# A change to a kernel

A Trainium2 kernel in raw Bass. Each change is traced through the code before it is run; then its result is given, and at the end why.

## The inputs

From the reference program:

~~~python
D_MODEL = 2048
BATCH = 1
SEQ = 256
DEPTH = 1
N_MIXERS = 3
PLE_DIM = 256
NORM_EPS = 1e-6
NEG_INF = -1e30
TINY = 1e-30
Q_BLOCK = 128
N_BUCKETS = 32
BUCKET_MAX_DIST = 2048
N_BIAS_HEADS = 16
LRU_WIDTH = D_MODEL
LRU_BLOCKS = 8
LRU_BLOCK_W = LRU_WIDTH // LRU_BLOCKS
CONV_W = 4
LRU_C = 8.0
DIL_PATTERNS = ((128, 1), (512, 4), (2048, 16))
N_DIL = len(DIL_PATTERNS)
DIL_HEADS = 16
DIL_HEAD_DIM = 64
DIL_WIDTH = DIL_HEADS * DIL_HEAD_DIM
DIL_IN_COLS = N_DIL * 3 * DIL_WIDTH + DIL_WIDTH
NSA_HEADS = 16
NSA_KV_GROUPS = 4
NSA_REP = NSA_HEADS // NSA_KV_GROUPS
NSA_HEAD_DIM = 128
NSA_WIDTH = NSA_HEADS * NSA_HEAD_DIM
NSA_KV_WIDTH = NSA_KV_GROUPS * NSA_HEAD_DIM
CMP_BLOCK = 32
CMP_STRIDE = 16
CMP_HIDDEN = 512
SEL_BLOCK = 64
SEL_TOPK = 16
WIN = 512
SEL_QCHUNK = 16
FORCE_BONUS = 1e4
NSA_SPLITS = (NSA_WIDTH,) + (NSA_KV_WIDTH,) * 6 + (3 * NSA_HEADS, NSA_WIDTH)
NSA_IN_COLS = sum(NSA_SPLITS)
N_BRANCHES = 3
POOL_WINDOWS = (2, 4, 8, 16)
N_POOL_GROUPS = 4
def setup_inputs(seed=0):
    out = dict(first_inputs(seed))
    for name, value in second_inputs(seed + 1).items():
        if name != "x":
            out[name + "_2"] = value
    return out
def setup_inputs(seed=0):
    import zlib
    import numpy as np
    out = dict(_drawn_inputs(seed))
    spreads = {}
    factors = {'a_b_r': 32.078, 'a_b_i': 8.0, 'pool_scale_2': 3.157, 'rel_bias_2': 2.752}
    for name, (base, spread) in spreads.items():
        noise = np.random.default_rng([zlib.crc32(name.encode()), seed]).standard_normal(out[name].shape)
        drawn = base * np.exp(spread * noise) if base else spread * noise
        out[name] = jnp.asarray(drawn.astype(out[name].dtype))
    for name, factor in factors.items():
        out[name] = (out[name] * factor).astype(out[name].dtype)
    return out
~~~

## The kernel

This version passes the check below. Parts that the changes do not touch are left out, as marked.

~~~python
from contextlib import ExitStack
import numpy as np
import concourse.bass as bass
from concourse import mybir
F32 = mybir.dt.float32
F32R = mybir.dt.float32r
BF16 = mybir.dt.bfloat16
ALU = mybir.AluOpType
ACT = mybir.ActivationFunctionType
AX_X = mybir.AxisListType.X
P = 128
T = 256
D = 2048
KT = D // P
EPS = 1e-6
CONV_W = 4
LRU_C = 8.0
PLE = 256
POOL_WINDOWS = (2, 4, 8, 16)
PAD_POOL = 16
HALF = D // 2
CONV2_W = 3
HEADS = 8
HD = 128
KV_HEADS = 2
GROUP = HEADS // KV_HEADS
IDX_HEADS = 16
# ... lines 28 to 32 left out
MLP = 4 * D
TOK_TILES = T // P
REV = P - 1 + T
MASKED = -1e38
TAKEN = -3e38
UNSELECTED = -1e30
WCOLS = 1024
CHUNK = 512
N_STAGE = 4
N_SPLIT = 4
AHEAD = N_SPLIT - 1
# ... lines 44 to 50 stand in the diff
VEC_COLS = 0
for _name, _n in VEC_SIZES:
    VEC[_name] = (VEC_COLS, _n)
    VEC_COLS += _n
CST = {"ident": (0, P), "flip": (P, P), "twice": (2 * P, P), "inv_count": (3 * P, 4 * PAD_POOL),
# ... lines 56 to 63 left out
        at = CST["inv_count"][0] + g * PAD_POOL
# ... lines 65 to 75 left out
class Queue:
    def __init__(self, done):
        self.items = []
        self.done = done
        self.count = 0
    def put(self, make, after=(), signal=True):
        if signal:
            self.count += 1
        self.items.append((make, [t for t in after if t is not None], (self.done, 1) if signal else None))
        return (self.done, self.count) if signal else None
    def put_dma(self, make, sem, after=()):
        sem[1] += 16
        self.items.append((make, [t for t in after if t is not None], (sem[0], 16)))
        return (sem[0], sem[1])
    def play(self, engine):
        seen = {}
        for make, after, inc in self.items:
            for sem, value in after:
                if seen.get(sem.name, 0) < value:
                    engine.wait_ge(sem, value)
                    seen[sem.name] = value
# ... lines 97 to 101 left out
class Tile:
    def __init__(self, src, ks, cols, products, needs):
        self.src = src
        self.ks = ks
        self.cols = cols
        self.products = products
# ... lines 108 to 114 stand in the diff
        cursor = [(nc.sbuf_base + 63) // 64 * 64]
        def at(name, shape, dt, offset):
            return nc.alloc_sbuf_tensor_at(name, shape, dt, offset=offset)
        def fixed(name, shape, dt=F32):
            size = int(np.prod(shape[1:])) * (2 if dt == BF16 else 4)
            t = at(name, shape, dt, cursor[0])
            cursor[0] += (size + 63) // 64 * 64
            return t
# ... lines 123 to 129 left out
        cst = fixed("cst", [P, CST_COLS])
        ones = fixed("ones", [P, P])
        ident_b = fixed("ident_b", [P, P], BF16)
# ... lines 133 to 138 stand in the diff
        wi = fixed("wi", [P, TOK_TILES, IDX_HEADS])
        top8 = fixed("top8", [P, 8])
        row_max = fixed("row_max", [P, 2, GROUP])
        row_sum = fixed("row_sum", [P, 2, GROUP])
        dummy = fixed("dummy", [P, 1])
        SPLIT_ACT = 2 * KT * T * 4
        region_a = cursor[0]
        region_b = region_a + SPLIT_ACT
        region_c = region_b + SPLIT_ACT
        def pair(name, kts, offset, offset_lo=None):
            lo_at = offset + kts * T * 4 if offset_lo is None else offset_lo
            return at(name + "_hi", [P, kts, T], F32R, offset), at(name + "_lo", [P, kts, T], F32R, lo_at)
        u1_hi, u1_lo = pair("u1", KT, region_a)
        g_hi, g_lo = pair("g", KT, region_b)
        h_hi, h_lo = pair("h", KT, region_a)
        u2_hi, u2_lo = pair("u2", KT, region_b)
        b_hi, b_lo = pair("b", 2 * HALF // P, region_a)
        mix_hi, mix_lo = pair("mix", KT, region_a)
        u3_hi, u3_lo = pair("u3", KT, region_b)
        hid_hi, hid_lo = pair("hid", MLP // 2 // P, region_a, region_c)
# ... lines 159 to 165 left out
        xc = at("xc", [P, 4, T], F32, o + 2048)
        xc_hi, xc_lo = pair("xc", 4, o + 6144)
# ... lines 168 to 172 left out
        bias = at("bias", [P, HEADS, T], F32, region_c)
# ... lines 174 to 185 left out
        prob = [at(f"prob{i}", [P, 2 * T], F32, o + 10240 + 2048 * i) for i in range(2)]
        relu = [at(f"relu{i}", [P, 2 * T], F32, o + 10240 + 2048 * i) for i in range(2)]
        onehot = at("onehot", [BUCKETS, REV], F32, o + 6144)
# ... lines 189 to 194 stand in the diff
        conv_y = at("conv_y", [P, 4, T], F32, y_base + 4096)
        conv_u = at("conv_u", [P, 4, T], F32, y_base + 8192)
        d_hi = at("d_hi", [P, 4, T], F32R, y_base + 12288)
        acc = [[ctx.enter_context(nc.psum_tensor(f"acc{s}{b}", [P, 2, T], F32)) for b in range(2)] for s in range(2)]
        misc = [ctx.enter_context(nc.psum_tensor(f"misc{i}", [P, 2 * T], F32)) for i in range(4)]
        sp_q = Queue(None)
        scalar = Queue(sem("scalar_done"))
        vector = Queue(sem("vector_done"))
        tensor = Queue(sem("tensor_done"))
        stage_in = [[sem(f"stage_in{i}"), 0] for i in range(N_STAGE)]
        second_half_in = [sem("second_half_in"), 0]
        vec_loaded = [sem("vec_loaded"), 0]
        cst_loaded = [sem("cst_loaded"), 0]
        x_in_sem = [[sem(f"x_in{i}"), 0] for i in range(KT // 2)]
        late_in = [sem("late_in"), 0]
        rev_out = [sem("rev_out"), 0]
        bias_in = [sem("bias_in"), 0]
        out_done = [sem("out_done"), 0]
        def act(out, in_, func, after=(), bias=None, scale=None, accum=None):
            kw = {}
            if bias is not None:
                kw["bias"] = bias
            if scale is not None:
                kw["scale"] = scale
            if accum is not None:
                kw["accum_out"] = accum
            return scalar.put(lambda e: e.activation(out, in_, func, **kw), after)
        def tt(out, a, b, op, after=()):
            return vector.put(lambda e: e.tensor_tensor(out, a, b, op), after)
        def ts(out, a, s1, s2, op0, op1, after=()):
            if s2 is None:
                return vector.put(lambda e: e.tensor_scalar(out, a, s1, None, op0), after)
            return vector.put(lambda e: e.tensor_scalar(out, a, s1, s2, op0, op1), after)
        def stt(out, a, s, b, op0, op1, after=()):
            return vector.put(lambda e: e.scalar_tensor_tensor(out=out, in0=a, scalar=s, in1=b, op0=op0, op1=op1), after)
        def vec_do(make, after=()):
            return vector.put(make, after)
        def mm(out, lhs, rhs, start, stop, after=(), signal=False):
            return tensor.put(lambda e: e.matmul(out, lhs, rhs, start=start, stop=stop, skip_group_check=True),
                              after, signal)
        def v_of(name, i):
            return vec[:, VEC[name][0] + i:VEC[name][0] + i + 1]
        def c_of(name):
            return cst[:, CST[name][0]:CST[name][0] + CST[name][1]]
        def as32(ap):
            return ap.bitcast(F32)
# ... lines 241 to 246 stand in the diff
        split_done = {}
        first_half_split = {}
        half_done = [None]
        now = [0]
        def soon(delay, fn):
            if delay == 0:
                fn()
            else:
                job(now[0] + delay, fn)
        def job(step, fn):
            jobs.setdefault(step, []).append(fn)
# ... lines 258 to 279 left out
        def multiply_tile(n):
            buf = n % N_SPLIT
            tile = tiles[n]
            products = tile.products(w_hi[:, buf, :], w_lo[:, buf, :])
            half = len(products) // 2
# ... lines 285 to 293 stand in the diff
                    token = mm(out_, lhs, rhs, start, stop, after, signal=i == len(products) - 1)
            tile_done.append(token)
        bank_free = [[], []]
        chunk_no = [0]
        def chunk_tiles(s, w, c0, act_hi, act_lo, ready, kts, k0=0):
            got_tiles = []
            per = WCOLS // CHUNK
            for i in range(0, kts, per):
                src = w[i * P:(i + per) * P, c0:c0 + CHUNK].rearrange("(k p) n -> p k n", p=P)
                def products(hi, lo, i=i):
# ... lines 304 to 307 left out
                    for dk, j in order:
                        kt = i + dk
                        c = dk * CHUNK + j * P
                        o_ = acc[s][j // 2][:, j % 2, :]
                        wh, wl = hi[:, c:c + P], lo[:, c:c + P]
                        xh, xl = act_hi[:, k0 + kt, :], act_lo[:, k0 + kt, :]
# ... lines 314 to 322 stand in the diff
            s = chunk_no[0] % 2
            chunk_no[0] += 1
            tiles.extend(chunk_tiles(s, w, c0, act_hi, act_lo, ready, kts, k0))
            job(len(tiles) - 1, lambda: epilogue(s))
# ... lines 327 to 353 left out
        def evacuated(s, tokens):
            bank_free[s] = list(tokens)
        norm = {}
        misc_free = [None] * 4
        tmp_free = [[] for _ in range(4)]
        def flat(ap):
            return ap.rearrange("p k t -> p (k t)")
        def both(rstd):
            return rstd[:, :].unsqueeze(1).broadcast_to([P, 2, T])
        def square_sums(bank, parts, after, first=True, last=True):
            todo = [(part, t_) for part in parts for t_ in range(TOK_TILES)]
            for i, (part, t_) in enumerate(todo):
                t = mm(misc[bank][:, T + t_:T + t_ + 1], part[:, t_ * P:(t_ + 1) * P], ones[:, 0:1],
# ... lines 367 to 390 stand in the diff
        t_ones = vec_do(lambda e: e.memset(ones[:, :], 1.0))
        act(dummy[:, :], ones[:, 0:1], ACT.Copy, [t_ones])
        t_xb_pad = vec_do(lambda e: e.memset(xb[:, :, 0:CONV_W - 1], 0.0))
# ... lines 394 to 418 left out
        decay, neg_decay = sp[:, 2, :], sp[:, 3, :]
        u1_ready = {}
# ... lines 421 to 429 stand in the diff
            if j == 0:
                sq["t"] = vec_do(lambda e: e.tensor_copy(squares[:, :], b[:, :]), [t])
            else:
# ... lines 433 to 445 stand in the diff
            def go(s):
                got = [tt(xb[:, 2 * b:2 * b + 2, CONV_W - 1:], acc[s][b][:, :, :], both(rstd_u), ALU.mult,
                          [tile_done[-1], state["rstd0"], t_xb_pad] + xb_free.get(c - 1, [])) for b in range(2)]
                evacuated(s, got)
                state["xb", c] = got
                if c == 0:
                    plan_conv(0, 1)
            return go
        def plan_conv(c, delay):
            for n in range(4):
# ... lines 456 to 463 stand in the diff
                for j in js:
                    kt = 4 * c + j
                    w_ = v_of("a_conv_w", kt * CONV_W + i)
# ... lines 467 to 474 left out
        def recurrence_gate(buf, w, name, key, n, c):
            def go():
                got = [act(buf[:, j, :], banks[j // 2][:, j % 2, :], ACT.Sigmoid,
                           [tile_done[-1]] + h_ready.get(c - 1, []), bias=v_of(name, 4 * c + j)) for j in range(4)]
                misc_free[n] = misc_free[n + 1] = got[3]
                state[key] = got[3]
                if key == "i":
# ... lines 482 to 488 stand in the diff
                    act(a_buf[:, j, :], r_buf[:, j, :], ACT.Exp, [state["r"], state["decay"]],
                        scale=neg_decay[:, 4 * c + j:4 * c + j + 1])
# ... lines 491 to 516 left out
        y_ready = {}
        def gate_epilogue(c):
            def go(s):
                ys = [y[:, 4 * c + 2 * b:4 * c + 2 * b + 2, :] for b in range(2)]
                got = [tt(ys[b], acc[s][b][:, :, :], both(rstd_u), ALU.mult, [tile_done[-1], state["rstd0"]])
                       for b in range(2)]
# ... lines 523 to 527 left out
            return go
        def gated(n):
# ... lines 530 to 538 stand in the diff
            recurrence_gate(r_buf, a_r, "b_r", "r", 0, c)
            recurrence_gate(i_buf, a_i, "b_i", "i", 2, c)
# ... lines 541 to 548 left out
        def add_squares(src, after, first):
            t = act(tmp[2][:, :], src, ACT.Square, list(after) + tmp_free[2])
            if first:
                sq["t"] = vec_do(lambda e: e.tensor_copy(squares[:, :], tmp[2][:, :]), [t, sq["t"]])
            else:
                sq["t"] = tt(squares[:, :], squares[:, :], tmp[2][:, :], ALU.add, [t, sq["t"]])
            tmp_free[2] = [sq["t"]]
            return t
        def all_squares():
            return [squares[:, 0:T], squares[:, T:2 * T]]
# ... lines 559 to 564 left out
            def go(s):
                got = []
                for b in range(2):
                    y_gained(s, b, c, gain, [tile_done[-1], y_ready.get(KT // 2 - 1)])
                    got.append(add_squares(flat(acc[s][b][:, :, :]), [], c == 0 and b == 0))
                evacuated(s, got)
            return go
        def y_last(gain, then):
            def go(s):
                t_banks = [half_done[0], tile_done[-1]]
                t_sum = square_sums(1, all_squares(), [sq["t"]], True, False)
                for b in range(2):
                    n = 2 + b
                    t = act(tmp[n][:, :], flat(acc[s][b][:, :, :]), ACT.Square, [t_banks[b]] + tmp_free[n])
# ... lines 579 to 585 stand in the diff
                then(t_rstd)
            return go
        def residual_pair(j, t_rstd, after=()):
# ... lines 589 to 598 left out
        def load_p():
            state["p32"] = scalar.put_dma(lambda e: e.dma_start(p32[:, :], p_in), p_in_sem, [tile_done[-1], y_ready[7]])
# ... lines 601 to 609 left out
        p_in_sem = [sem("p_in"), 0]
        pp_ready = {}
# ... lines 612 to 618 stand in the diff
                got = [act(flat(pp[:, 4 * c + 2 * b:4 * c + 2 * b + 2, :]), flat(acc[s][b][:, :, :]), ACT.Copy,
                           [tile_done[-1]]) for b in range(2)]
                evacuated(s, got)
                pp_ready[c] = got[1]
# ... lines 623 to 635 stand in the diff
        def ple_epilogue(c):
            def go(s):
# ... lines 638 to 641 left out
                def finish_x(b):
                    j = 4 * c + 2 * b
                    xs = flat(x[:, j:j + 2, :])
                    t = tt(gs[b], gs[b], flat(pp[:, j:j + 2, :]), ALU.mult, [got[b], pp_ready[c]])
                    t = tt(xs, xs, gs[b], ALU.add, [t])
# ... lines 647 to 653 stand in the diff
                for n, (fn, b) in enumerate(((finish_x, 0), (finish_x, 1), (split_x, 0), (split_x, 1), (square_x, 0),
                                             (square_x, 1))):
                    soon(n + 1, lambda fn=fn, b=b: fn(b))
                if c == 3:
# ... lines 658 to 670 stand in the diff
            state["late"] = scalar.put_dma(lambda e: e.dma_start(ahead[:, :, :], ahead_in), late_in)
        def bias_rev():
# ... lines 673 to 680 left out
        def tail_chunk(epilogue):
# ... lines 682 to 684 left out
            for k0 in range(0, KT, per):
                src = w_tail[:, k0:k0 + per, :]
                def products(hi, lo, k0=k0):
                    got = []
                    for dk in range(per):
                        kt = k0 + dk
                        c = slice(dk * TAIL, (dk + 1) * TAIL)
                        o_ = acc[s][0][0:TAIL, 0, :]
                        xh, xl = u2_hi[:, kt, :], u2_lo[:, kt, :]
# ... lines 694 to 700 stand in the diff
        def tail_epilogue(s):
            kiwi = tmp[3][:, 0:T]
            t = tt(kiwi[0:TAIL, :], acc[s][0][0:TAIL, 0, :], rstd_u[0:TAIL, :], ALU.mult,
                   [tile_done[-1], state["rstd2"]] + tmp_free[3])
# ... lines 705 to 717 left out
        def copy_epilogue(dst, j0, key, scale=1.0):
            def go(s):
                got = [stt(dst[:, j0 + 2 * b:j0 + 2 * b + 2, :], acc[s][b][:, :, :], scale, both(rstd_u), ALU.mult,
                           ALU.mult, [tile_done[-1], state["rstd2"]]) for b in range(2)]
                evacuated(s, got)
                state[key] = got[1]
            return go
        def kv_chunk():
            s = chunk_no[0] % 2
            chunk_no[0] += 1
            for i in range(0, KT, 2):
                src = w_in[i * P:(i + 2) * P, C_KV:C_KV + CHUNK].rearrange("(k p) n -> p k n", p=P)
                def products(hi, lo, i=i):
                    got = []
                    for dk in range(2):
# ... lines 733 to 740 left out
                        for t_ in range(TOK_TILES):
                            c = dk * CHUNK + KV_HEADS * HD
                            o_ = acc[s][1][:, t_, :]
                            tok = slice(t_ * P, (t_ + 1) * P)
                            wh, wl = hi[:, c:c + KV_HEADS * HD], lo[:, c:c + KV_HEADS * HD]
                            got += [(o_, xh[:, tok], wh, kt == 0 and t_ == 0, False), (o_, xl[:, tok], wh, False, False),
# ... lines 747 to 753 stand in the diff
                    t2 = act(v[:, t_, :], acc[s][1][:, t_, :], ACT.Copy, [tile_done[-1], state["rstd2"]],
                             scale=rstd_col[:, t_:t_ + 1])
# ... lines 756 to 828 left out
                tok = tensor.put(lambda e, dst=dst, src=src: e.transpose(dst, src, c_of("ident")),
                                 [unit[n], misc_free[2]], b == 3)
# ... lines 831 to 890 left out
        order = [units[2], units[3], units[0], units[4], units[5], units[1]]
        n_units = len(order)
        GAP = 3
        for n, (t_, hh, nk) in enumerate(order):
# ... lines 895 to 899 left out
        for n, (t_, hh, nk) in enumerate(order):
# ... lines 901 to 910 left out
            def go(s):
                got = [tt(pool_u[:, 2 * b:2 * b + 2, :], acc[s][b][:, :, :], both(rstd_u), ALU.mult,
                          [tile_done[-1], state.get("pool_u_free")]) for b in range(2)]
                evacuated(s, got)
                for g in range(2):
                    soon(3 * g + 1, lambda g=g: window_sums(c, g, got[g]))
                    soon(3 * g + 3, lambda g=g: pool_difference(c, g))
# ... lines 918 to 948 left out
            state["d", c, g] = t
        def pool_out_chunk(c):
# ... lines 951 to 957 stand in the diff
                state["d_free"] = tile_done[-1]
                got = []
# ... lines 960 to 1034 left out
        mix = {}
# ... lines 1036 to 1047 left out
        def up_chunk(n, c, hi, lo, k0, ready):
            def go(s):
                got = []
                for b in range(2):
# ... lines 1052 to 1056 left out
                                      [tile_done[-1], mix["gates"], mix["y_free"]]))
                        continue
                    bb = tmp[b]
                    got.append(tt(bb[:, :], flat(acc[s][b][:, :, :]), g, ALU.mult,
                                  [tile_done[-1], mix["gates"]] + tmp_free[b]))
# ... lines 1062 to 1069 stand in the diff
        gate_chunk(0, 0)
        pool_out_chunk(1)
        for c in range(2):
# ... lines 1073 to 1087 left out
        def ready_mix(kt):
            return [mix["mixed", kt // 2]]
        for c in range(3):
# ... lines 1091 to 1119 stand in the diff
            n0 = 2 * (c % 2)
            buf = tmp[n0:n0 + 2]
            def go(s):
# ... lines 1123 to 1125 left out
                                   both(rstd_u), ALU.max, ALU.mult, [tile_done[-1], state["rstd3"]] + tmp_free[n0 + b]))
# ... lines 1127 to 1133 left out
                def lows():
                    for b in range(2):
                        j = 4 * c + 2 * b
                        t = tt(flat(hid_lo[:, j:j + 2, :]), buf[b][:, :], as32(flat(hid_hi[:, j:j + 2, :])),
                               ALU.subtract, [low_of[b]])
                        tmp_free[n0 + b] = [t]
                        hid_ready[j // 2] = t
# ... lines 1141 to 1201 stand in the diff
            load_x(n // 2)
            load_tile(n)
            load_tile(n + 1)
# ... lines 1205 to 1234 left out
def kernel(**inputs):
# ... lines 1236 to 1239 left out
    get = {k_: _np.asarray(v_) for k_, v_ in inputs.items()}
# ... lines 1241 to 1243 left out
    def columns(a):
        return features(a).reshape(P, -1)
# ... lines 1246 to 1252 stand in the diff
    }
    packed = [columns(parts[name]) for name, _ in VEC_SIZES[:-1]]
# ... lines 1255 to 1258 left out
    arrays = {
# ... lines 1260 to 1262 left out
        "ple_proj": get["ple_w_proj"][0], "ple_gate": get["ple_w_gate"][0], "a_in": get["a_w_in"][0],
        "a_r": get["a_w_r"][0], "a_i": get["a_w_i"][0], "a_out": get["a_w_out"][0], "w_in": w_in,
# ... lines 1265 to 1279 stand in the diff
~~~

## The check

Each version is built for the chip and then run in the instruction-level simulator with its race detector on. The run must end, and the outputs must be finite and agree with the reference within bounds. A version can fail by a data race, a semaphore race, a deadlock, NaN or inf, wrong values, a read of memory that it has not written, or a refusal by the build. The simulator fills memory that was never written with NaN and refuses most reads of bytes that still belong to an earlier tile.

## Change 1, to the kernel above

~~~diff
--- before.py
+++ after.py
@@ -44,7 +44,7 @@
 C_POOL, C_UCONV, C_CGATE, C_BGATE, C_Q, C_KV, C_QI, C_KI, C_WI = (
     0, 1024, 2048, 3072, 4096, 5120, 5632, 6656, 6720)
 TAIL = IDX_DIM + IDX_HEADS
-VEC_SIZES = [("norm_pre", KT), ("norm_post", KT), ("gain0", KT), ("gain1", KT), ("gain2", KT), ("gain3", KT),
+VEC_SIZES = [("norm_pre", KT), ("norm_post", KT), ("gain0", KT), ("gain1", KT), ("gain2", KT),
              ("a_conv_w", KT * CONV_W), ("a_conv_b", KT), ("b_r", KT), ("b_i", KT), ("lam", KT),
              ("pool_scale", HALF // P), ("conv_w", HALF // P * CONV2_W), ("b_gate", 3 * KT)]
 VEC = {}
@@ -108,7 +108,7 @@
         self.needs = needs
 def build(nc, x_in, p_in, vec_in, cst_in, ahead_in, onehot_in, table_in, rev_dram,
           ple_proj, ple_gate, a_in, a_r, a_i, a_out, w_in, w_tail, pool_w, w_branch, w_gate, w_out, w_up, w_down,
-          out):
+          gain3_in, out):
     with ExitStack() as ctx:
         def sem(name):
             return ctx.enter_context(nc.semaphore(name))
@@ -133,6 +133,7 @@
         tmp = [fixed(f"tmp{i}", [P, 2 * T]) for i in range(4)]
         rstd_u = fixed("rstd_u", [P, T])
         rstd_col = fixed("rstd_col", [P, TOK_TILES])
+        chunk_sums = fixed("chunk_sums", [P, D // CHUNK, TOK_TILES])
         rstd_diag = fixed("rstd_diag", [P, TOK_TILES, P])
         squares = fixed("squares", [P, 2 * T])
         sp = fixed("sp", [P, 4, KT])
@@ -189,6 +190,7 @@
         rev = at("rev", [HEADS, REV], F32, o + 7680)
         table = at("table", [BUCKETS, HEADS], F32, o + 9216)
         gates = at("gates", [P, 4, T], F32, o + 14336)
+        gain3_row = at("gain3_row", [P, D], F32, region_c + MLP // 2 // P * T * 4)
         pool_u = at("pool_u", [P, 4, T], F32, y_base)
         conv_z = at("conv_z", [P, 4, T], F32, y_base)
         d_lo = at("d_lo", [P, 4, T], F32R, y_base + 4096)
@@ -241,6 +243,9 @@
         def split(hi, lo, src, after=()):
             t_hi = act(hi, src, ACT.Copy, after)
             return tt(lo, src, as32(hi), ALU.subtract, [t_hi])
+        def split_later(hi, lo, src, after, then):
+            t_hi = act(hi, src, ACT.Copy, after)
+            soon(1, lambda: then(tt(lo, src, as32(hi), ALU.subtract, [t_hi])))
         tiles = []
         jobs = {}
         tile_done = []
@@ -285,9 +290,9 @@
             for i, (out_, lhs, rhs, start, stop) in enumerate(products):
                 after = []
                 if i == 0:
-                    after = [first_half_split[n]] + tile.needs()
+                    after = [first_half_split[n]] + tile.needs(0)
                 elif i == half:
-                    after = [split_done[n]]
+                    after = [split_done[n]] + tile.needs(1)
                 if i == half - 1:
                     half_done[0] = mm(out_, lhs, rhs, start, stop, after, signal=True)
                 else:
@@ -314,9 +319,9 @@
                         got += [(o_, wh, xh, kt == 0 and j % 2 == 0, False), (o_, wh, xl, False, False),
                                 (o_, wl, xh, False, kt == kts - 1)]
                     return got
-                def needs(i=i):
-                    return (list(bank_free[s]) if i == 0 else []) + \
-                        [t for dk in range(per) for t in ready(k0 + i + dk)]
+                def needs(half, i=i):
+                    return (list(bank_free[s]) if i == half == 0 else []) + \
+                        [t for dk in range(per) if i + per == kts or dk == half for t in ready(k0 + i + dk)]
                 got_tiles.append(Tile(src, per, WCOLS, products, needs))
             return got_tiles
         def chunk(w, c0, act_hi, act_lo, ready, epilogue, kts, k0=0):
@@ -367,24 +372,33 @@
                        first and i == 0, last and i >= len(todo) - TOK_TILES, list(after) + [misc_free[bank]],
                        signal=i == len(todo) - 1)
             return t
-        def rms(bank, after):
+        def rms_columns(bank, after):
             t = act(rstd_col[:, :], misc[bank][:, T:T + TOK_TILES], ACT.Sqrt, after, bias=c_of("eps"), scale=1.0 / D)
             t = vec_do(lambda e: e.reciprocal(rstd_col[:, :], rstd_col[:, :]), [t])
-            t = tt(rstd_diag[:, :, :], c_of("ident").unsqueeze(1).broadcast_to([P, TOK_TILES, P]),
-                   rstd_col[:, :].unsqueeze(2).broadcast_to([P, TOK_TILES, P]), ALU.mult, [t])
-            return mm(misc[bank][:, 0:T], ones[:, :], flat(rstd_diag[:, :, :]), True, True, [t], signal=True)
-        def rms_u(after, readers):
-            t = act(rstd_u[:, :], misc[0][:, 0:T], ACT.Copy, [rms(0, after)] + readers)
-            misc_free[0] = t
-            return t
+            return tt(rstd_diag[:, :, :], c_of("ident").unsqueeze(1).broadcast_to([P, TOK_TILES, P]),
+                      rstd_col[:, :].unsqueeze(2).broadcast_to([P, TOK_TILES, P]), ALU.mult, [t])
+        def rms_row(bank, after):
+            return mm(misc[bank][:, 0:T], ones[:, :], flat(rstd_diag[:, :, :]), True, True, after, signal=True)
+        def plan_rms_u(key, sums, readers):
+            def columns():
+                state["diag"] = rms_columns(0, [state["sums"]])
+            def row():
+                t = rms_row(0, [state["diag"]])
+                state[key] = misc_free[0] = act(rstd_u[:, :], misc[0][:, 0:T], ACT.Copy, [t] + readers())
+            def summed():
+                state["sums"] = sums()
+            summed()
+            soon(1, columns)
+            soon(2, row)
         def load_sqrt():
             act(dummy[:, :], c_of("eps"), ACT.Sqrt, [(cst_loaded[0], 16)])
-        def gained_split(kt, gain, hi, lo, after):
+        def gained_split(kt, gain, hi, lo, after, ready, delay):
             got = [act(hi[:, kt + d, :], x[:, kt + d, :], ACT.Copy, after, scale=v_of(gain, kt + d)) for d in range(2)]
-            for d in range(2):
-                t = stt(lo[:, kt + d, :], x[:, kt + d, :], v_of(gain, kt + d), as32(hi[:, kt + d, :]), ALU.mult,
-                        ALU.subtract, [got[d]])
-            return t
+            def lows():
+                for d in range(2):
+                    ready[kt + d] = stt(lo[:, kt + d, :], x[:, kt + d, :], v_of(gain, kt + d),
+                                        as32(hi[:, kt + d, :]), ALU.mult, ALU.subtract, [got[d]])
+            soon(delay, lows)
         def load_x(j):
             sp_q.put_dma(lambda e: e.dma_start(x[:, 2 * j:2 * j + 2, :], x_in[:, 2 * j:2 * j + 2, :]), x_in_sem[j])
         t_vec = scalar.put_dma(lambda e: e.dma_start(vec[:, :], vec_in), vec_loaded)
@@ -421,9 +435,9 @@
         state = {}
         sq = {"t": None}
         def ready_u(kt):
-            return [u1_ready[kt // 2]]
+            return [u1_ready[kt]]
         def first_gain(j):
-            u1_ready[j] = gained_split(2 * j, "norm_pre", u1_hi, u1_lo, [(x_in_sem[j][0], 16), t_vec])
+            gained_split(2 * j, "norm_pre", u1_hi, u1_lo, [(x_in_sem[j][0], 16), t_vec], u1_ready, 0)
         def first_squares(j):
             b = tmp[j % 4]
             t = act(b[:, :], flat(x[:, 2 * j:2 * j + 2, :]), ACT.Square, [(x_in_sem[j][0], 16)] + tmp_free[j % 4])
@@ -433,13 +447,12 @@
                 sq["t"] = tt(squares[:, :], squares[:, :], b[:, :], ALU.add, [t, sq["t"]])
             tmp_free[j % 4] = [sq["t"]]
         def first_rms():
-            t = square_sums(0, all_squares(), [sq["t"], t_ones])
-            state["rstd0"] = rms_u([t, (cst_loaded[0], 16)], [])
+            plan_rms_u("rstd0", lambda: square_sums(0, all_squares(), [sq["t"], t_ones, (cst_loaded[0], 16)]), list)
         for j in range((AHEAD + 1) // 2, KT // 2):
             job(2 * j - AHEAD, lambda j=j: first_gain(j))
         for j in range(KT // 2):
             job(j + 3, lambda j=j: first_squares(j))
-        job(12, first_rms)
+        job(11, first_rms)
         softplus(16)
         xc_ready, h_ready, xb_free = {}, {}, {}
         def xb_epilogue(c):
@@ -456,8 +469,9 @@
                 js, taps = ((0, 1), (2, 3))[n // 2], ((0, 1), (2, 3))[n % 2]
                 soon(delay + n, lambda js=js, taps=taps: conv(c, js, taps))
             def conv_split():
-                xc_ready[c] = split(flat(xc_hi[:, :, :]), flat(xc_lo[:, :, :]), flat(xc[:, :, :]),
-                                    xb_free[c] + [state.get("xc_read"), state.get("t_buf_free")])
+                split_later(flat(xc_hi[:, :, :]), flat(xc_lo[:, :, :]), flat(xc[:, :, :]),
+                            xb_free[c] + [state.get("xc_read"), state.get("t_buf_free")],
+                            lambda t: xc_ready.__setitem__(c, t))
             soon(delay + 4, conv_split)
         def conv(c, js, taps):
             for i in taps:
@@ -482,7 +496,7 @@
                     state["xc_read"] = tile_done[-1]
                     plan_scan(c)
             banks = [misc[n + b][:, :].rearrange("p (k t) -> p k t", k=2) for b in range(2)]
-            block_tile(w, 2 * c, banks, xc_hi, xc_lo, lambda: [xc_ready[c], misc_free[n], misc_free[n + 1]], go)
+            block_tile(w, 2 * c, banks, xc_hi, xc_lo, lambda half: [xc_ready[c], misc_free[n], misc_free[n + 1]], go)
         def plan_scan(c):
             def decays():
                 for j in range(4):
@@ -530,9 +544,10 @@
             j, b = 2 * n, 2 + n % 2
             t = tt(tmp[b][:, :], flat(hs[:, j:j + 2, :]), flat(y[:, j:j + 2, :]), ALU.mult,
                    [state["silu", n // 2]] + h_ready[n // 2] + tmp_free[b])
-            t = split(flat(g_hi[:, j:j + 2, :]), flat(g_lo[:, j:j + 2, :]), tmp[b][:, :], [t])
-            tmp_free[b] = [t]
-            y_ready[n] = t
+            def done(t):
+                tmp_free[b] = [t]
+                y_ready[n] = t
+            split_later(flat(g_hi[:, j:j + 2, :]), flat(g_lo[:, j:j + 2, :]), tmp[b][:, :], [t], done)
         def xb_chunk(c):
             chunk(a_in, c * CHUNK, u1_hi, u1_lo, ready_u, xb_epilogue(c), KT)
         def ri_chunk(c):
@@ -579,7 +594,7 @@
                     t_sum = square_sums(1, [tmp[n][:, 0:T], tmp[n][:, T:2 * T]], [t], False, b == 1)
                     tmp_free[n] = [t_sum]
                 sq["t"] = t_sum
-                t_rstd = rms(1, [t_sum])
+                t_rstd = rms_row(1, [rms_columns(1, [t_sum])])
                 got = [y_gained(s, b, 3, gain, []) for b in range(2)]
                 state["y"] = got[1]
                 evacuated(s, got)
@@ -612,7 +627,8 @@
         h_split = {}
         def after_a_out(t_rstd):
             state["rstd1"] = t_rstd
-            residual1(0)
+            for j in range(KT // 2):
+                soon((3 * j + 1) // 2, lambda j=j: residual1(j))
         chunk(a_out, 3 * CHUNK, g_hi, g_lo, ready_g, y_last("norm_post", after_a_out), KT)
         def pp_epilogue(c):
             def go(s):
@@ -623,13 +639,10 @@
             return go
         def residual1(j):
             t = residual_pair(j, state["rstd1"], [state["y"]] if j >= 6 else [])
-            h_split[j] = split(flat(h_hi[:, 2 * j:2 * j + 2, :]), flat(h_lo[:, 2 * j:2 * j + 2, :]),
-                               flat(x[:, 2 * j:2 * j + 2, :]), [t])
+            split_later(flat(h_hi[:, 2 * j:2 * j + 2, :]), flat(h_lo[:, 2 * j:2 * j + 2, :]),
+                        flat(x[:, 2 * j:2 * j + 2, :]), [t], lambda t: h_split.__setitem__(j, t))
         for c in range(4):
             chunk(ple_proj, c * CHUNK, p_hi, p_lo, lambda kt: [state["p"]], pp_epilogue(c), PLE // P)
-            job(len(tiles) - 1, lambda c=c: residual1(c + 1))
-        for j in range(5, KT // 2):
-            job(len(tiles) + 2 * (j - 5), lambda j=j: residual1(j))
         def ready_h(kt):
             return [h_split[kt // 2]]
         u2_ready = {}
@@ -647,7 +660,7 @@
                     state["x", b] = t
                 def split_x(b):
                     j = 4 * c + 2 * b
-                    u2_ready[j // 2] = gained_split(j, "gain0", u2_hi, u2_lo, [state["x", b]])
+                    gained_split(j, "gain0", u2_hi, u2_lo, [state["x", b]], u2_ready, 1)
                 def square_x(b):
                     j = 4 * c + 2 * b
                     add_squares(flat(x[:, j:j + 2, :]), [state["x", b]], c == 0 and b == 0)
@@ -658,13 +671,13 @@
                     soon(7, norm2)
             return go
         def norm2():
-            state["rstd2"] = rms_u([square_sums(0, all_squares(), [sq["t"]])], [state["rstd_u_read"]])
+            plan_rms_u("rstd2", lambda: square_sums(0, all_squares(), [sq["t"]]), lambda: [state["rstd_u_read"]])
         ple = [(ple_gate, c * CHUNK, h_hi, h_lo, ready_h, ple_epilogue(c), KT) for c in range(4)]
         chunk_pair(*ple[:2])
         for c in range(2, 4):
             chunk(*ple[c])
         def ready_u2(kt):
-            return [u2_ready[kt // 2]]
+            return [u2_ready[kt]]
         def bias_table():
             t1 = scalar.put_dma(lambda e: e.dma_start(onehot[:, :], onehot_in), late_in, [tile_done[-1]])
             t1 = scalar.put_dma(lambda e: e.dma_start(table[:, :], table_in), late_in)
@@ -694,7 +707,7 @@
                         got += [(o_, hi[:, c], xh, kt == 0, False), (o_, hi[:, c], xl, False, False),
                                 (o_, lo[:, c], xh, False, kt == KT - 1)]
                     return got
-                def needs(k0=k0):
+                def needs(half, k0=k0):
                     return (list(bank_free[s]) if k0 == 0 else []) + [t for d in range(per) for t in ready_u2(k0 + d)]
                 tiles.append(Tile(src, per, per * TAIL, products, needs))
             job(len(tiles) - 1, lambda: epilogue(s))
@@ -747,7 +760,7 @@
                                     (o_, xh[:, tok], wl, False, kt == KT - 1)]
                     return got
                 tiles.append(Tile(src, 2, WCOLS, products,
-                                  lambda i=i: (list(bank_free[s]) if i == 0 else []) + ready_u2(i)))
+                                  lambda half, i=i: (list(bank_free[s]) if i == 0 else []) + ready_u2(i + half)))
             def epilogue(s=s):
                 t1 = tt(k[:, :, :], acc[s][0][:, :, :], both(rstd_u), ALU.mult, [tile_done[-1]])
                 for t_ in range(TOK_TILES):
@@ -951,7 +964,7 @@
             s = chunk_no[0] % 2
             chunk_no[0] += 1
             block_tile(pool_w, 2 * c, acc[s], d_hi, d_lo,
-                       lambda: list(bank_free[s]) + [state["d", c, 0], state["d", c, 1]],
+                       lambda half: list(bank_free[s]) + [state["d", c, 0], state["d", c, 1]],
                        lambda: pool_out_epilogue(c)(s))
         def pool_out_epilogue(c):
             def go(s):
@@ -1062,8 +1075,8 @@
                     t = tt(ys, ys, bb[:, :], ALU.add, [got[b]])
                     tmp_free[b] = [t]
                     if n == 2:
-                        mix["mixed", 2 * c + b] = split(flat(mix_hi[:, j:j + 2, :]), flat(mix_lo[:, j:j + 2, :]),
-                                                        ys, [t])
+                        split_later(flat(mix_hi[:, j:j + 2, :]), flat(mix_lo[:, j:j + 2, :]), ys, [t],
+                                    lambda t, b=b: mix.__setitem__(("mixed", 2 * c + b), t))
                 evacuated(s, got)
                 mix["gates_free"] = got[1]
             chunk(w_branch[n], c * CHUNK, hi, lo, ready, go, HALF // P, k0=k0)
@@ -1091,29 +1104,38 @@
             chunk(w_out, c * CHUNK, mix_hi, mix_lo, ready_mix, y_epilogue(c, "gain1"), KT)
             if c == 1:
                 job(len(tiles) - 1, load_sqrt)
-        u3_ready = {}
+        u3_ready, x_final = {}, {}
         def after_out(t_rstd):
             state["rstd_y3"] = t_rstd
+            soon(15, load_gain_row)
             for j in range(KT // 2):
                 soon(3 * j // 2, lambda j=j: residual3(j))
                 if j < KT // 4:
                     soon(3 * j // 2 + 2,
-                         lambda j=j: add_squares(flat(x[:, 2 * j:2 * j + 2, :]), [u3_ready[j]], j == 0))
+                         lambda j=j: add_squares(flat(x[:, 2 * j:2 * j + 2, :]), [x_final[j]], j == 0))
                 else:
                     soon(3 * j // 2 + 1, lambda j=j: late_squares(j))
-            soon(13, norm3)
         def late_squares(j):
             n = 2 + j % 2
-            if j == KT // 4:
-                square_sums(0, all_squares(), [sq["t"]], True, False)
-            t = act(tmp[n][:, :], flat(x[:, 2 * j:2 * j + 2, :]), ACT.Square, [u3_ready[j]] + tmp_free[n])
-            state["sums3"] = square_sums(0, [tmp[n][:, 0:T], tmp[n][:, T:2 * T]], [t], False, j == KT // 2 - 1)
-            tmp_free[n] = [state["sums3"]]
-        def norm3():
-            state["rstd3"] = rms_u([state["sums3"]], [mix["gates"]])
+            t = act(tmp[n][:, :], flat(x[:, 2 * j:2 * j + 2, :]), ACT.Square, [x_final[j]] + tmp_free[n])
+            def sums():
+                return square_sums(0, [tmp[n][:, 0:T], tmp[n][:, T:2 * T]], [t], False, j == KT // 2 - 1)
+            def add_up():
+                if j == KT // 4:
+                    square_sums(0, all_squares(), [sq["t"]], True, False)
+                tmp_free[n] = [sums()]
+            if j < KT // 2 - 1:
+                soon(2, add_up)
+            else:
+                soon(1, lambda: plan_rms_u("rstd3", sums, lambda: [mix["gates"]]))
+        def load_gain_row():
+            state["gain3_row"] = scalar.put_dma(lambda e: e.dma_start(gain3_row[:, :], gain3_in.broadcast_to([P, D])),
+                                                gain_row_in, [tile_done[-1]])
+        gain_row_in = [sem("gain_row_in"), 0]
         def residual3(j):
             t = residual_pair(j, state["rstd_y3"], [state["y"]] if j >= 6 else [])
-            u3_ready[j] = gained_split(2 * j, "gain2", u3_hi, u3_lo, [t])
+            x_final[j] = t
+            gained_split(2 * j, "gain2", u3_hi, u3_lo, [t], u3_ready, min(j, 1))
         chunk(w_out, 3 * CHUNK, mix_hi, mix_lo, ready_mix, y_last("gain1", after_out), KT)
         hid_ready = {}
         def up_epilogue(c):
@@ -1141,61 +1163,120 @@
                 soon(1, hidden)
                 soon(2, lows)
             return go
-        def down_epilogue(half, c):
-            def go(s):
-                if half == 0:
-                    got = [act(flat(y[:, 4 * c + 2 * b:4 * c + 2 * b + 2, :]), flat(acc[s][b][:, :, :]), ACT.Copy,
-                               [tile_done[-1]] + [misc_free[1]]) for b in range(2)]
-                    evacuated(s, got)
-                    mix["half0", c] = got[1]
-                    return
-                t_banks = [half_done[0], tile_done[-1]]
-                got = []
-                for b in range(2):
-                    j = 4 * c + 2 * b
-                    ys = flat(y[:, j:j + 2, :])
-                    got.append(tt(ys, flat(acc[s][b][:, :, :]), ys, ALU.add, [t_banks[b], mix["half0", c]]))
-                    if c < 3:
-                        def squares_and_gain(b=b, ys=ys):
-                            t = add_squares(ys, [got[b]], c == 0 and b == 0)
-                            soon(2, lambda: y_gain3(c, b, [t]))
-                        soon(b + 1, squares_and_gain)
-                evacuated(s, got)
-                if c == 3:
-                    finish(got)
-            return go
-        def y_gain3(c, b, after):
+        def turn_x(j):
+            bank = 2 + j % 2
             for d in range(2):
-                kt = 4 * c + 2 * b + d
-                state["y_gained", 2 * c + b] = act(y[:, kt, :], y[:, kt, :], ACT.Copy, after, scale=v_of("gain3", kt))
-        def finish(got):
-            t_sum = square_sums(1, all_squares(), [sq["t"]], True, False)
-            squared = []
-            for b in range(2):
-                n = 2 + b
-                t = act(tmp[n][:, :], flat(y[:, 12 + 2 * b:14 + 2 * b, :]), ACT.Square, [got[b]] + tmp_free[n])
-                t_sum = square_sums(1, [tmp[n][:, 0:T], tmp[n][:, T:2 * T]], [t], False, b == 1)
-                squared.append(t)
-            t_rstd = rms(1, [t_sum])
-            for b in range(2):
-                y_gain3(3, b, [squared[b]])
-            for j in range(KT // 2):
-                t = residual_pair(j, t_rstd, [state["y_gained", j]])
-                sp_q.put_dma(lambda e, j=j: e.dma_start(out[:, 2 * j:2 * j + 2, :], x[:, 2 * j:2 * j + 2, :]),
-                             out_done, [t])
+                for t_ in range(TOK_TILES):
+                    n = d * TOK_TILES + t_
+                    t = tensor.put(lambda e, d=d, t_=t_, n=n: e.transpose(
+                        misc[bank][:, n * P:(n + 1) * P], x[:, 2 * j + d, t_ * P:(t_ + 1) * P], c_of("ident")),
+                        [misc_free[bank], u3_ready[KT - 1]], n == 3)
+            def back():
+                state["x_turned"] = misc_free[bank] = act(flat(x[:, 2 * j:2 * j + 2, :]), misc[bank][:, :],
+                                                          ACT.Copy, [t])
+            soon(1, back)
+        def y_tok(t_, c):
+            kt = t_ * (KT // TOK_TILES) + 2 * c
+            return flat(y[:, kt:kt + 2, :])
+        def down_chunk(half, c):
+            s = chunk_no[0] % 2
+            chunk_no[0] += 1
+            rows = w_down[half * (MLP // 2):(half + 1) * (MLP // 2), :]
+            per = WCOLS // CHUNK
+            for i in range(0, hidden_kt, per):
+                src = rows[i * P:(i + per) * P, c * CHUNK:(c + 1) * CHUNK].rearrange("(k p) n -> p k n", p=P)
+                def products(hi, lo, i=i):
+                    got = []
+                    order = [(dk, t_) for dk in range(per) for t_ in range(TOK_TILES)]
+                    if i + per == hidden_kt:
+                        order.sort(key=lambda o: o[1])
+                    for dk, t_ in order:
+                        kt = i + dk
+                        o_ = flat(acc[s][t_][:, :, :])
+                        tok = slice(t_ * P, (t_ + 1) * P)
+                        xh, xl = hid_hi[:, kt, tok], hid_lo[:, kt, tok]
+                        wh, wl = (w_[:, dk * CHUNK:(dk + 1) * CHUNK] for w_ in (hi, lo))
+                        got += [(o_, xh, wh, kt == 0, False), (o_, xh, wl, False, False),
+                                (o_, xl, wh, False, kt == hidden_kt - 1)]
+                    return got
+                def needs(half, i=i):
+                    return (list(bank_free[s]) if i == half == 0 else []) + \
+                        [t for dk in range(per) for t in [hid_ready[(i + dk) // 2]]]
+                tiles.append(Tile(src, per, WCOLS, products, needs))
+            job(len(tiles) - 1, lambda: (down_epilogue if half == 0 else last_epilogue if c == 3 else
+                                         sum_epilogue)(s, c))
+        def down_epilogue(s, c):
+            got = [act(y_tok(t_, c), flat(acc[s][t_][:, :, :]), ACT.Copy, [tile_done[-1], misc_free[1]])
+                   for t_ in range(TOK_TILES)]
+            evacuated(s, got)
+            mix["half0", c] = got[1]
+        def add_half(s, t_, c, after):
+            return tt(y_tok(t_, c), flat(acc[s][t_][:, :, :]), y_tok(t_, c), ALU.add, [after, mix["half0", c]])
+        def token_squares(t_, c, after):
+            t = act(tmp[2 + t_][:, :], y_tok(t_, c), ACT.Square, [after] + tmp_free[2 + t_],
+                    accum=chunk_sums[:, c, t_:t_ + 1])
+            tmp_free[2 + t_] = [t]
+            return t
+        def gain_row_times(out_, t_, c, after):
+            return tt(out_, y_tok(t_, c), gain3_row[:, c * CHUNK:(c + 1) * CHUNK], ALU.mult,
+                      [after, state["gain3_row"]])
+        def sum_epilogue(s, c):
+            got = [add_half(s, t_, c, tile_done[-1]) for t_ in range(TOK_TILES)]
+            evacuated(s, got)
+            def squares_and_gain(t_):
+                t = token_squares(t_, c, got[t_])
+                soon(2, lambda: gain_row_times(y_tok(t_, c), t_, c, t))
+                mix["squares", c, t_] = t
+            for t_ in range(TOK_TILES):
+                soon(t_ + 1, lambda t_=t_: squares_and_gain(t_))
+            def add_up():
+                t = tt(chunk_sums[:, 0, :], chunk_sums[:, 0, :], chunk_sums[:, 1, :], ALU.add,
+                       [mix["squares", 2, 1]])
+                t = tt(chunk_sums[:, 0, :], chunk_sums[:, 0, :], chunk_sums[:, 2, :], ALU.add, [t])
+                mix["mean"] = ts(chunk_sums[:, 0, :], chunk_sums[:, 0, :], 1.0 / D, EPS, ALU.mult, ALU.add, [t])
+            if c == 2:
+                soon(5, add_up)
+        def last_epilogue(s, c):
+            rstd = {}
+            def complete(t_):
+                t = add_half(s, t_, c, half_done[0] if t_ == 0 else tile_done[-1])
+                t_sq = token_squares(t_, c, t)
+                rstd[t_] = act(rstd_col[:, t_:t_ + 1], chunk_sums[:, c, t_:t_ + 1], ACT.Sqrt, [t_sq, mix["mean"]],
+                               bias=chunk_sums[:, 0, t_:t_ + 1], scale=1.0 / D)
+                gain_row_times(tmp[t_][:, :], t_, c, tmp_free[t_][0])
+            def invert(t_):
+                col = rstd_col[:, t_:t_ + 1]
+                rstd[t_] = vec_do(lambda e: e.reciprocal(col, col), [rstd[t_]])
+            def finish(t_, c_):
+                ys = (tmp[t_][:, :] if c_ == c else y_tok(t_, c_)).rearrange("p (k f) -> p k f", k=4)
+                xs = x[:, 4 * c_:4 * c_ + 4, t_ * P:(t_ + 1) * P]
+                t = stt(ys, ys, rstd_col[:, t_:t_ + 1], xs, ALU.mult, ALU.add, [rstd[t_], state["x_turned"]])
+                dst = out[t_ * P:(t_ + 1) * P, c_ * CHUNK:(c_ + 1) * CHUNK].rearrange("p (k f) -> p k f", k=4)
+                sp_q.put_dma(lambda e: e.dma_start(dst, ys), out_done, [t])
+            complete(0)
+            invert(0)
+            finish(0, 0)
+            complete(1)
+            finish(0, 1)
+            finish(0, 2)
+            invert(1)
+            finish(0, 3)
+            for c_ in range(4):
+                finish(1, c_)
             sp_q.items.append((None, [(out_done[0], out_done[1])], None))
         hidden_kt = MLP // 2 // P
         for half in range(2):
-            ups = [(w_up, half * (MLP // 2) + c * CHUNK, u3_hi, u3_lo, lambda kt: [u3_ready[kt // 2]],
+            ups = [(w_up, half * (MLP // 2) + c * CHUNK, u3_hi, u3_lo, lambda kt: [u3_ready[kt]],
                     up_epilogue(c), KT) for c in range(MLP // 2 // CHUNK)]
             if half == 0:
                 chunk_pair(*ups[:2])
             for c in range(2 if half == 0 else 0, len(ups)):
                 chunk(*ups[c])
-            rows = w_down[half * (MLP // 2):(half + 1) * (MLP // 2), :]
+            if half == 0:
+                for j in range(KT // 2):
+                    job(len(tiles) + 2 * j - 2 * KT, lambda j=j: turn_x(j))
             for c in range(4):
-                chunk(rows, c * CHUNK, hid_hi, hid_lo, lambda kt: [hid_ready[kt // 2]],
-                      down_epilogue(half, c), hidden_kt)
+                down_chunk(half, c)
                 if (half, c) == (1, 1):
                     job(len(tiles), load_sqrt)
         for n in range(0, N_STAGE, 2):
@@ -1246,7 +1327,7 @@
     gains = get["norm_gains_2"][0]
     parts = {
         "norm_pre": get["norm_pre"][0], "norm_post": get["norm_post"][0],
-        "gain0": gains[0], "gain1": gains[1], "gain2": gains[2], "gain3": gains[3],
+        "gain0": gains[0], "gain1": gains[1], "gain2": gains[2],
         "a_conv_w": get["a_conv_w"][0], "a_conv_b": get["a_conv_b"][0],
         "b_r": get["a_b_r"][0].reshape(-1), "b_i": get["a_b_i"][0].reshape(-1), "lam": get["a_lam"][0],
         "pool_scale": get["pool_scale_2"][0], "conv_w": get["conv_w_2"][0],
@@ -1265,15 +1346,17 @@
         "w_tail": tail.reshape(KT, P, TAIL).transpose(1, 0, 2), "pool_w": get["pool_w_2"][0],
         "w_branch": get["w_branch_2"][0], "w_gate": get["w_gate_2"][0], "w_out": get["w_out_2"][0],
         "w_up": get["w_up_2"][0], "w_down": get["w_down_2"][0],
+        "gain3": gains[3:4],
     }
     arrays = {f"in_{k_}": _np.ascontiguousarray(v_) for k_, v_ in arrays.items()}
     nc = _bacc.Bacc("TRN2", target_bir_lowering=False, num_devices=1)
     ap = {k_[3:]: nc.dram_tensor(k_, v_.shape, _mybir.dt.from_np(v_.dtype), kind="ExternalInput").ap()
           for k_, v_ in arrays.items()}
-    out = nc.dram_tensor("out_dram", (P, KT, T), _mybir.dt.float32, kind="ExternalOutput").ap()
+    out = nc.dram_tensor("out_dram", (T, D), _mybir.dt.float32, kind="ExternalOutput").ap()
     rev_dram = nc.dram_tensor("rev_dram", (HEADS, REV), _mybir.dt.float32).ap()
     build(nc, ap["x"], ap["p"], ap["vec"], ap["cst"], ap["ahead"], ap["onehot"], ap["table"], rev_dram,
           ap["ple_proj"], ap["ple_gate"], ap["a_in"], ap["a_r"], ap["a_i"], ap["a_out"], ap["w_in"], ap["w_tail"],
-          ap["pool_w"], ap["w_branch"], ap["w_gate"], ap["w_out"], ap["w_up"], ap["w_down"], out)
+          ap["pool_w"], ap["w_branch"], ap["w_gate"], ap["w_out"], ap["w_up"], ap["w_down"],
+          ap["gain3"], out)
     got = _run(nc, [arrays], core_ids=[0]).results[0]["out_dram"]
-    return _np.ascontiguousarray(got.transpose(2, 1, 0)).reshape(1, T, D)
+    return _np.ascontiguousarray(got).reshape(1, T, D)
~~~

### Trace

1. Hunks in order.
- `gain3` leaves `VEC_SIZES` (64 bytes per partition); `gain3_in` becomes a `build` argument.
- `chunk_sums` [P,4,2] is new; `gain3_row` [P,2048] F32 sits at `region_c + 32*256*4`.
- `split_later` delays the low half by one step; `needs` takes a half index.
- `rms` becomes `rms_columns`, `rms_row`, `plan_rms_u`, spread over three steps.
- `gained_split` fills `ready[kt + d]` itself; its readers now index by kt.
- Residual 1, the mix split and norm 3 are rescheduled.
- `turn_x` transposes x through `misc[2]`/`misc[3]` in place.
- `down_chunk` swaps operands, so results lie tokens on partitions; three new epilogues sum, square and store.
- The host declares `out` as (T, D).

2. Are the readiness indices consistent? `gained_split` writes `ready[kt]` and `ready[kt+1]`, and `ready_u`, `ready_u2` and the ups read `[kt]`. `ready_h` keeps `kt // 2` with `h_split[j]`, and mix keeps `2 * c + b`. All agree.

3. Halves. For an ordinary tile, half 0 asks for dk = 0 and half 1 for dk = 1. The last tile asks for both in each half. In `down_chunk` the last tile sorts by `t_`: six products for token tile 0, then six for tile 1, so `half` = 6 and `half_done[0]` marks bank `acc[s][0]` complete. The second-half weights (dk = 1) are needed from product 3. How `first_half_split` is made for such a tile is in left-out lines, so that is not settled here.

4. Norm 3 timing. `late_squares` runs at steps 7, 8, 10, 11 for j = 4..7. `add_up` runs at 9, 10, 12; j = 7 plans its sum at 12, registered after j = 6's job, so the accumulation order holds. Columns run at 13, row at 14. The first up epilogue belongs to a pair of 8-tile chunks, so it comes later. `tmp_free[3]` is not renewed after j = 7, but the next writer waits on `state["rstd3"]`, which follows that matmul. Closed. Norm 2 now finishes at +9 rather than +7; the chunk order that first reads `state["rstd2"]` is left out.

5. `turn_x`: 64 up tiles precede it, so jobs fall at offsets 32, 34, ... 46 of them. Transposes wait on `misc_free[bank]` and `u3_ready[KT - 1]`, a Vector token after all earlier Vector uses of x. Scalar's square readers precede the square sums on PE, which precede the transposes that the copy-back waits on. Slot n = 2d + t_ lands flat at d*256 + t_*128, that is x[token, 2j+d, t_*128 + f]. `finish` reads `x[:, 4*c_:4*c_+4, t_*P:(t_+1)*P]`, matching 512 features. Alternating banks carry a fresh `misc_free` from `back` before reuse two trips later. Layout is right.

6. `down_chunk` operands: lhs `xh` is [P,128 tokens], rhs `wh` is [P,512], output [128,512] F32, one 2 KiB bank. `kt == 0` starts each bank once. `y_tok` covers y blocks 8*t_ + 2c, so the eight (t_, c) pairs cover 16 blocks without overlap. `mix["half0", c]` is the second copy's Scalar token, which covers both copies. Legal and ordered.

7. `gain3_row` starts exactly where `hid_lo` (32*256*4 = 32768 bytes) ends. Earlier tenants and the position of `y` are in left-out lines. The DMA waits on `tile_done[-1]`, and readers wait on `state["gain3_row"]`. `chunk_sums` takes back the 64 bytes `vec` lost.

8. `sum_epilogue`, c = 0, 1, 2: the square waits on `got[t_]`, and the in-place gain multiply waits on square token t, so it comes after both the add and the Scalar read. `add_up` passes every Vector token on explicitly: `[mix["squares", 2, 1]]`, `[t]`, `[t]`. It runs five steps into a 16-tile chunk. `mix["mean"]` is the partial mean plus EPS; the final Sqrt adds the fourth chunk times 1/D through bias and scale. The arithmetic holds.

9. `last_epilogue`, c = 3. `complete(0)` puts on Vector `t = add_half(...)`, which writes `y_tok(0, 3)`. On Scalar it puts the square (waiting on t) and the Sqrt. Then on Vector: `gain_row_times(tmp[t_][:, :], t_, c, tmp_free[t_][0])`, whose first input is `y_tok(0, 3)`. What does that read wait on? Only `[after, state["gain3_row"]]`, with `after` = `tmp_free[0][0]`. That entry was last set by `lows` of up chunk 6 in half 1 (n0 = 0), many Vector instructions before the add. The other token is the DMA's. Neither is t or follows from t.

10. Is something between them in the Vector queue? `complete` puts the add and then the multiply; the square and Sqrt go to Scalar. The two Vector instructions are neighbours. The add writes 512 fp32 per partition and the next instruction reads the same 512 with no wait covering the write. The Trainium skill on VectorE says the pipeline drain does not make a same-engine read-after-write safe without a semaphore, and describes a stale tail on such a pair. Queue order therefore does not close this.

11. Might a later wait rescue it? `invert(0)` waits for the Sqrt, after the multiply has read. `complete(1)` repeats the pair on `y_tok(1, 3)` with `tmp_free[1][0]`, likewise old. The rest is ordered: `finish(0, 3)` reads tmp[0] after waiting on the reciprocal token, a later Vector count, and the output DMA waits on its `stt`.

12. Weighing. Shapes, layouts and the norm arithmetic close where printed. The pair in `complete` is an unordered write and read of the same SBUF bytes on every schedule, and the race detector is on. Left-out placement and the loader are only possible faults. The forecast is a data race on `y_tok(t_, 3)` between the half-sum and the gain multiply.

Verdict before the run: it fails with a data race (chance of passing: 22 in 100).

### Result

The version failed with a data race.

~~~text
RaceCondition: Single-core race (core 0)
READ(y_50) without proper synchronization with prior op WRITE(y_50) which is DVE instruction #1339, but this READ is only synchronized with DVE instructions through #1338.
Prior Instruction I-6802 : DVE TensorTensor wait:S[tensor_done]>=1419 out=[dt.float32@y_50_set+1536:[[4096, 128], [1, 512]]] in=[dt.float32@acc10_set:[[512, 128], [1, 512]], dt.float32@y_50_set+1536:[[4096, 128], [1, 512]]] op=AluOpType.add  update:S[vector_done]++1
Current Instruction I-6803 : DVE TensorTensor out=[dt.float32@tmp0_58_set:[[512, 128], [1, 512]]] in=[dt.float32@y_50_set+1536:[[4096, 128], [1, 512]], dt.float32@gain3_row_124_set+1536:[[2048, 128], [1, 512]]] op=AluOpType.mult  update:S[vector_done]++1
~~~

## Trying a fix

Steps 9 and 10 found this fault. I-6802 (DVE #1339) is the `add_half` of `complete(0)`; +1536 is `y_tok(0, 3)`. I-6803 is its `gain_row_times` into `tmp[0]`, ordered only through #1338. `complete(1)` repeats the slip; `sum_epilogue` does not. The shared call must wait on `t`.

~~~diff
--- before.py
+++ after.py
@@ -1244,5 +1244,5 @@
                 rstd[t_] = act(rstd_col[:, t_:t_ + 1], chunk_sums[:, c, t_:t_ + 1], ACT.Sqrt, [t_sq, mix["mean"]],
                                bias=chunk_sums[:, 0, t_:t_ + 1], scale=1.0 / D)
-                gain_row_times(tmp[t_][:, :], t_, c, tmp_free[t_][0])
+                gain_row_times(tmp[t_][:, :], t_, c, t)
             def invert(t_):
                 col = rstd_col[:, t_:t_ + 1]
~~~

In both calls of `complete`, the multiply now waits for the add's Vector count. That count also covers the older Vector token of `lows` in `tmp_free[t_]`, so dropping it leaves `tmp[t_]` protected. No count, space or queue order changes, and the add does not depend on the multiply, so no deadlock arises. The printed waits of `finish` and the output DMAs hold. A second fault in the tail, or wrong values that the race report hid, remains the risk. Chance of passing: 88 in 100.

The patched version passed the check.

The pass confirms that waiting on the add's token closes the reported race in `complete(0)`, and that no further fault trips the check; the patched version was not run on a chip. The patch cures the fault and gives up only the start of the multiply before the add has signalled. "The shared call must wait on `t`" is too strong: `t_sq`, a Scalar square that itself waits on the add, would order it too. The printed lines show no further place to mend.

## Why change 1 failed

The rule is on the VectorE page of the Trainium skill: queue order and DRAIN do not make a same-engine read-after-write safe without a semaphore. Before the change, `finish` applied the gain on Scalar with `[squared[b]]`, a square that itself waited on the add.

Whether a chip would give wrong values here is open. The page's stale tail on trn2 came from a `tensor_copy` that read only the tail of the tile just written, about the last 32 bf16 columns. This fp32 multiply starts at the first of 512 columns and reaches the tail last, and the pair was not run on a chip.

The trace in hindsight. The forecast before the run was right, and steps 9 and 10 decided it. Step 8 mislabels one token: `mix["squares", 2, 1]` comes from an `act` and is a Scalar token, not a Vector one; the order it describes still holds. Recounted and holding: step 4's late squares at 7, 8, 10, 11 and `add_up` at 9, 10, 12; step 5's 64 up tiles with `turn_x` at offsets 32 to 46; step 3's twelve products with half 6. Step 11's order for `tmp[0]` holds too, so `finish` needed no new wait. Steps 3, 4 and 7 leave the loader, chunk order and placement to left-out lines; the patched version's pass settles those for the simulator only. The same pair for t_ = 1 was not reported, since the run stopped at the first; the patched version mends both through the one shared line.

To carry over. When a rewritten epilogue puts a Vector read directly behind the Vector write of the same bytes, check that the read waits on that write's own token or on one that follows from it, not on an older one kept for the output buffer.
